# A change to a kernel

A Trainium2 kernel in raw Bass. Each change is traced through the code before it is run; then its result is given, and at the end why.

## The inputs

From the reference program:

~~~python
D_MODEL = 1024
BATCH = 1
SEQ = 256
DEPTH = 2
CHUNK = 64
Q_BLOCK = 128
RMS_EPS = 1e-6
SUBLN_EPS = 1e-5
D_MIX = D_MODEL
D_FF = 4 * D_MODEL
DA_WIDTH = D_MIX // 4
DA_V = 64
DA_HEADS = DA_WIDTH // DA_V
DA_QK = DA_V // 2
MLA_WIDTH = D_MIX // 4
MLA_V = 64
MLA_HEADS = MLA_WIDTH // MLA_V
MLA_NOPE = 64
MLA_ROPE = 32
MLA_Q_LORA = D_MODEL // 4
MLA_KV_LORA = D_MODEL // 8
ROPE_THETA = 10000.0
SSM_WIDTH = D_MIX - DA_WIDTH - MLA_WIDTH
SSM_HEAD_DIM = 64
SSM_HEADS = SSM_WIDTH // SSM_HEAD_DIM
SSM_GROUPS = 2
SSM_STATE = 64
CONV_WIDTH = 4
CONV_CH = SSM_WIDTH + 2 * SSM_GROUPS * SSM_STATE
IN_SIZES = (DA_WIDTH, DA_WIDTH, DA_WIDTH, MLA_Q_LORA, MLA_KV_LORA, MLA_ROPE, SSM_WIDTH, CONV_CH, SSM_HEADS)
D_IN = sum(IN_SIZES)
DEPTH_2 = 1
HEAD_DIM = 64
D_RWKV = D_MODEL // 2
RWKV_HEADS = D_RWKV // HEAD_DIM
DECAY_LORA = 64
ICL_LORA = 64
GATE_LORA = 128
RWKV_GN_EPS = 64e-5
D_MOBA = D_MODEL // 2
MOBA_HEADS = D_MOBA // HEAD_DIM
MOBA_BLOCK = 256
MOBA_TOPK = 3
def setup_inputs(seed=0):
    out = dict(first_inputs(seed))
    for name, value in second_inputs(seed + 1).items():
        if name != "x":
            out[name + "_2"] = value
    return out
def setup_inputs(seed=0):
    import zlib
    import numpy as np
    out = dict(_drawn_inputs(seed))
    spreads = {}
    factors = {'diff_lambda': 4.063,
     'diff_subln_g': 149.075,
     'mla_q_norm_g': 31.306,
     'mla_kv_norm_g': 28.959,
     'conv_b': 3.45,
     'ssm_norm_g': 118.792,
     'rwkv_w2_2': 4.917,
     'rwkv_a0_2': 6.912,
     'rwkv_k_k_2': 4.683,
     'rwkv_k_a_2': 3.62,
     'rwkv_ln_w_2': 4.846,
     'rwkv_ln_b_2': 8.0,
     'ssm_a_re_2': 200.0,
     'ssm_glu_b_2': 22.533,
     'gate_b_2': 4.346,
     'router_group_b_2': 8.0,
     'router_expert_b_2': 20.848,
     'ln2_b_2': 2.735,
     'ssm_a_im_2': 32.008,
     'ssm_b_re_2': 37.88,
     'ssm_b_im_2': 44.027,
     'ssm_c_re_2': 37.696,
     'ssm_c_im_2': 38.648,
     'ssm_log_dt_2': 32.568}
    for name, (base, spread) in spreads.items():
        noise = np.random.default_rng([zlib.crc32(name.encode()), seed]).standard_normal(out[name].shape)
        drawn = base * np.exp(spread * noise) if base else spread * noise
        out[name] = jnp.asarray(drawn.astype(out[name].dtype))
    for name, factor in factors.items():
        out[name] = (out[name] * factor).astype(out[name].dtype)
    return out
~~~

## The kernel

This version passes the check below. Parts that the changes do not touch are left out, as marked.

~~~python
import math
import numpy as np
import concourse.bass as bass
from concourse import mybir
from concourse.alu_op_type import AluOpType as ALU
F32 = mybir.dt.float32
F32R = mybir.dt.float32r
I32 = mybir.dt.int32
ACT = mybir.ActivationFunctionType
AX = mybir.AxisListType.X
MULT, ADD, SUB, MAX, MIN = ALU.mult, ALU.add, ALU.subtract, ALU.max, ALU.min
P = 128
# ... lines 13 to 26 left out
        self.c, self.engine, self.e, self.sem, self.count = c, engine, e, sem, 0
# ... lines 28 to 35 left out
    def wait_ge(self, *name):
        while name not in self.c.at:
            yield name
        self.wait_value(*self.c.at[name])
# ... lines 40 to 49 left out
        of = {"tensor": nc.tensor, "vector": nc.vector, "scalar": nc.scalar, "gpsimd": nc.gpsimd, "sync": nc.sync}
# ... lines 51 to 74 left out
    def of(self, *name):
        return self.place[name]
# ... lines 77 to 95 left out
    def wait_ge(self, lane, name):
        while name not in self.index:
            yield name
        n = self.index[name]
        lane.wait_value(self.full[n % RING], 16 * (n // RING + 1))
# ... lines 101 to 177 left out
        self.banks = [nc.alloc_psum_tensor(f"bank{i}", [P, 512], F32).ap() for i in range(8)]
# ... lines 179 to 190 left out
def keep_going(c, pe, bank, count):
    for _ in range(count):
        pe.e.matmul(bank[:, 0:P], c.identity, c.identity, start=True, stop=True)
# ... lines 194 to 207 left out
def split_rows(pe, bank, xT, w, width=256):
# ... lines 209 to 224 left out
    def of(self, n):
        return tuple(self.pieces[n][0](buffer) for buffer in self.pairs[n % len(self.pairs)])
# ... lines 227 to 375 left out
def ada_banks(c, g):
    return c.latent_banks if g == 2 else c.ada_banks
# ... lines 378 to 382 left out
    bank = yield from c.ada_banks.take(pe, "ada vectors", l)
# ... lines 384 to 422 left out
    bank = c.ada_banks.of("ada vectors", l)
# ... lines 424 to 513 left out
        bank = (yield from banks.take(pe, *key, k0)) if t == 0 else banks.of(*key, k0)
# ... lines 515 to 522 left out
        bank = yield from banks.take(pe, *key, k0)
# ... lines 524 to 531 left out
        bank = banks.of(*key, k0)
# ... lines 533 to 544 left out
        bank = banks.of(*key, k0)
# ... lines 546 to 607 left out
        bank = yield from c.proj_banks.take(pe, "in", l, n)
# ... lines 609 to 651 left out
    pe, banks = c.proj.pe, c.begun_banks
# ... lines 653 to 660 left out
        bank = yield from banks.take(pe, "latent q", l, t)
# ... lines 662 to 664 left out
        bank = yield from banks.take(pe, "latent kv", l, t)
# ... lines 666 to 700 left out
    act, banks = c.proj.act, c.begun_banks
# ... lines 702 to 725 left out
        bank = c.begun_banks.of("latT", l, k0)
# ... lines 727 to 987 left out
    bank = yield from c.up_banks.take(pe, "up", l, n)
# ... lines 989 to 1067 left out
        bank = yield from banks.take(pe, *key, h0)
# ... lines 1069 to 1087 left out
    pe, banks = c.diff.pe, c.diff_banks
# ... lines 1089 to 1105 left out
        bank = yield from banks.take(pe, "diff out", l, t)
# ... lines 1107 to 1113 left out
    act, banks, total = c.diff.act, c.diff_banks, s.d_total
# ... lines 1115 to 1138 left out
        bank = banks.of("diff out", l, t)[:, 0:256]
# ... lines 1140 to 1143 left out
    dve, banks, total = c.diff.dve, c.diff_banks, s.d_total
# ... lines 1145 to 1174 left out
def latent_tensor(c, s, l):
    pe, banks = c.latent.pe, c.latent_banks
# ... lines 1177 to 1208 left out
    bank = yield from banks.take(pe, *key)
# ... lines 1210 to 1216 left out
def latent_scalar(c, s, l):
    act, banks, total = c.latent.act, c.latent_banks, s.l_total
# ... lines 1219 to 1246 left out
def latent_vector(c, s, l):
    dve, banks = c.latent.dve, c.latent_banks
# ... lines 1249 to 1265 left out
    dve.e.tensor_copy(s.hT[:, 2:4, :], as_cols(banks.of("latent out", l))).then_inc(*dve.mark("yT", l, "latent"))
    dve.also("read", "latent out", l)
def state_space_tensor(c, s, l):
    pe, banks, outs = c.ssm.pe, c.ssm_banks, c.banks[2:4]
    yield from pe.wait_ge("conv", l, 5)
    for g in range(2):
        bank = yield from banks.take(pe, "bc", l, g)
# ... lines 1273 to 1278 left out
        bank = yield from banks.take(pe, "xs", l, t)
# ... lines 1280 to 1284 left out
    bank = yield from banks.take(pe, "sum col", l)
# ... lines 1286 to 1309 left out
    act, banks = c.ssm.act, c.ssm_banks
# ... lines 1311 to 1323 left out
            yield from act.wait_ge("applied", l, h - 2)
        bank, mix = banks.of("sums", l, h), s.mix[h % 2]
        for u, cols in ((0, slice(0, SEQ)), (1, slice(SEQ, SEQ + P))):
            ins = act.e.activation(mix[:, cols], bank[:, cols], ACT.Exp, bias=s.neg_sum[:, u, h:h + 1])
        ins.then_inc(*act.mark("read", "sums", l, h))
        yield STEP
def state_space_vector(c, s, l):
    dve, banks, outs = c.ssm.dve, c.ssm_banks, c.banks[2:4]
    heads = lambda v: v.rearrange("p (h e) -> p h e", h=8)
    yield STEP
    for t in range(TT):
        yield from dve.wait_ge("read", "xs", l, t)
        dve.e.tensor_tensor(heads(s.xd[:, t, :]), heads(s.xs[:, t, :]), s.dt[:, t, :].unsqueeze(2).to_broadcast([P, 8, 64]),
                            MULT).then_inc(*dve.mark("xd", l, t))
    yield STEP
    yield from dve.wait_ge("sum col", l)
    dve.e.tensor_scalar(s.neg_sum, banks.of("sum col", l)[:, 0:16].rearrange("p (t h) -> p t h", t=TT), -1.0, None, MULT).then_inc(
        *dve.mark("read", "sum col", l))
    dve.also("neg sum", l)
    yield STEP
    for h in range(8):
        mix = s.mix[h % 2]
        yield from dve.wait_ge("read", "sums", l, h)
        yield from dve.wait_ge("read", "bc", l, h // 4)
        dve.e.tensor_tensor(mix, mix, s.bc[:, h // 4, :], MULT).then_inc(*dve.mark("mixed", l, h))
        yield STEP
    yield from dve.wait_ge("applied", l, 7)
    for t in range(TT):
        out = s.work[:, t, 512:1024]
        yield from dve.wait_ge("skip", l, t)
        dve.e.tensor_tensor(out, outs[t], s.xs_d[:, t, :], ADD).then_inc(*dve.mark("read", "ssm outs", l, t))
        dve.wait_own()
        dve.e.tensor_tensor(out, out, s.z[:, t, :], MULT).then_inc(*dve.mark("ssm gated", l, t))
def skip_gpsimd(c, s, l):
    pool = c.start.pool
    for mask, dst in ((c.q_mask, s.l_qT), (c.k_mask, s.l_kT)):
        pool.wait_own()
        pool.e.tensor_copy(dst[96:98, :, :], mask[96:98, :].unsqueeze(1).to_broadcast([2, 4, SEQ])).then_inc(*pool.mark())
    pool.also("mask rows", l)
    pool.wait_own()
    heads = lambda v: v.rearrange("p (h e) -> p h e", h=8)
    for t in range(TT):
        yield from pool.wait_ge("read", "xs", l, t)
        pool.e.tensor_tensor(heads(s.xs_d[:, t, :]), heads(s.xs[:, t, :]), s.d_skip.unsqueeze(2).to_broadcast([P, 8, 64]),
                             MULT).then_inc(*pool.mark("skip", l, t))
def branch_norms_scalar(c, s, l):
    act = c.ssm.act
    act.e.activation(c.warm, c.ones[:, 0:1], ACT.Sqrt).then_inc(*act.mark())
    yield from rsqrt_scalar(act, s.d_small, "diff norm", l)
    for t in range(TT):
        yield from act.wait_ge("ssm gated", l, t)
        for g in range(2):
            cols = slice(256 * g, 256 * g + 256)
            act.wait_own()
            ins = squares_scalar(act, s.y_work[:, cols], s.y_small[:, 2 * t + g:2 * t + g + 1], s.work[:, t, 512:1024][:, cols])
        ins.then_inc(*act.mark("ssm squares", l, t))
    yield from rsqrt_scalar(act, s.y_small, "ssm norm", l)
def branch_norms_vector(c, s, l):
    dve = c.diff.dve
    yield from dve.wait_ge("diff sums", l, TT - 1)
    dve.e.tensor_scalar(s.d_small, s.d_small, 1.0 / 64, 1e-5, MULT, ADD).then_inc(*dve.mark("diff norm", l, "variance"))
    yield from rsqrt_end_vector(dve, s.d_small, "diff norm", l)
    dve.wait_own()
    for t in range(TT):
        yield from dve.wait_ge("read", "diff out", l, t)
        yh = s.work[:, t, 0:256].rearrange("p (h e) -> p h e", h=4)
        dve.e.tensor_tensor(yh, yh, s.d_small[:, 4 * t:4 * t + 4].unsqueeze(2).to_broadcast([P, 4, 64]), MULT).then_inc(*dve.mark())
        dve.wait_own()
        dve.e.tensor_tensor(yh, yh, s.subln.unsqueeze(1).to_broadcast([P, 4, 64]), MULT).then_inc(*dve.mark("diff y", l, t))
    for t in range(TT):
        yield from dve.wait_ge("ssm squares", l, t)
    dve.e.tensor_scalar(s.y_small, s.y_small, 1.0 / 256, 1e-6, MULT, ADD).then_inc(*dve.mark("ssm norm", l, "variance"))
    yield from rsqrt_end_vector(dve, s.y_small, "ssm norm", l)
    dve.wait_own()
    for t in range(TT):
        for g in range(2):
            part = s.work[:, t, 512 + 256 * g:768 + 256 * g]
            dve.e.scalar_tensor_tensor(part, part, s.y_small[:, 2 * t + g:2 * t + g + 1], s.ssm_norm[:, 256 * g:256 * g + 256], MULT,
                                       MULT).then_inc(*dve.mark("ssm y", l, t, g))
    yield from dve.wait_ge("diff yT", l, 0)
# ... lines 1404 to 1411 stand in the diff
    yield from row_transposes_tensor(c, c.ssm.pe, c.ssm_banks, s.work[:, :, 512:1024], 4, "ssm yT", l)
def first_block_memory(c):
    mem = c.mem.part()
    c.causal, c.q_mask, c.k_mask = mem.new("causal", TT, SEQ), mem.new("q_mask", SEQ), mem.new("k_mask", SEQ)
    c.before, c.early_rows, c.late_keys = (mem.new(name, P) for name in ("before", "early_rows", "late_keys"))
    rope_memory(c, mem)
    c.layers = []
    for l in range(DEPTH):
        s = State()
        s.hT, s.lambda_init = c.hT, 0.8 - 0.6 * math.exp(-0.3 * l)
        s.vec, s.mod = mem.new(f"vec{l}", V_ROWS), mem.new(f"mod{l}", 48)
        s.in_scale_m, s.in_scale_f = mem.new(f"in_scale_m{l}", 8), mem.new(f"in_scale_f{l}", 8)
        s.gate_m, s.gate_f = mem.new(f"gate_m{l}", D), mem.new(f"gate_f{l}", D)
        c.layers.append(s)
    c.work, c.junk_at = mem.new("work", TT, D), mem.at
    c.junk = [mem.new(f"junk{n}", D) for n in range(2)]
    c.small, c.sums, c.warm = mem.new("small", 2, TT), mem.new("sums", 2, TT, 2), mem.new("warm", 1)
    ada_size = P + D + 2 * SLOT + 8
    ada = mem.part(ada_size)
    for l, s in enumerate(c.layers):
        again = lambda: Region(c, ada.end - ada_size, ada.end)
        modulation_memory(c, s, l, again())
        mixer_memory(c, s, l, mem.part())
        mem = Region(c, ada.end, mem.end)
        mlp_memory(c, s, l, mem.part())
        again = Region(c, ada.end, mem.end)
        s.out_pair = again.split(f"out_in{l}", KT, SEQ)
        again = Region(c, s.mlp_later_at, mem.end)
        s.out_highs = [again.new(f"out_weights{l}_{n}", KT, SEQ, dtype=F32R) for n in range(4)]
        mem = Region(c, ada.end, mem.end)
        pieces = layer_pieces(c.a, l)
        s.ada_pieces, s.out_pieces = pieces["ada"], pieces["out"]
        s.in_weights = Pairs(c, c.proj, ("in", l), pieces["in"], s.in_pairs)
        s.mlp_weights = Pairs(c, c.mlp, ("mlp", l), pieces["mlp"], s.mlp_pairs)
ATTENTION = ("ssm", "diff", "latent")
def first_block_tensor(c):
    ada = modulation_tensor(c, c.layers[0], 0)
    yield from some_steps(ada, 1)
    for t in range(TT):
        yield from turned_rows_tensor(c.rows.pe, c.row_banks, c.work, t, ("mixer norm", 0, "rows"), "mixer in", 0)
    keep_going(c, c.rows.pe, c.banks[4], 26)
    yield from some_steps(ada, KT)
    keep_going(c, c.rows.pe, c.banks[4], 15)
    for l, s in enumerate(c.layers):
        if l:
            yield from c.rows.pe.wait_ge("mod", l, 0)
            keep_going(c, c.rows.pe, c.banks[7], 13)
            for t in range(TT):
                yield from turned_rows_tensor(c.rows.pe, c.turn_banks, c.work, t, ("mixer norm", l, "rows"), "mixer in", l)
            keep_going(c, c.rows.pe, c.banks[7], 12)
            yield from meet(c, "tensor", l - 1, "mlp")
        yield from weave(projections_tensor(c, s, l), in_turn(ada, 9, 1), begun_tensor(c, s, l))
# ... lines 1464 to 1469 stand in the diff
        keep_going(c, c.out.pe, c.banks[4], 18)
        yield from turned[1]
        keep_going(c, c.out.pe, c.banks[4], 8)
        yield from meet(c, "tensor", l, "out")
        beside = []
        if l + 1 < DEPTH:
            ada = modulation_tensor(c, c.layers[l + 1], l + 1)
            beside = [every_other(ada, 2 * KT)]
        else:
            ada = iter(())
        for k in (4, 6):
            yield from c.mlp.pe.wait_ge("read", "mlp in", l, k)
        yield from c.mlp.pe.wait_ge("read", "mlp in", l, 0)
        yield from c.mlp.pe.wait_ge("read", "mlp in", l, 2)
        yield from weave(mlp_tensor(c, s, l), *beside)
    for t in range(TT):
        yield from turned_rows_tensor(c.rows.pe, c.turn_banks, c.x, t, ("mlp out norm", DEPTH - 1, "x"), "x cols")
    keep_going(c, c.rows.pe, c.banks[7], 10)
    yield from meet(c, "tensor", DEPTH - 1, "mlp")
def first_block_vector(c):
    dve = c.rows.dve
    s = c.layers[0]
    ada = modulation_vector(c, s, 0, s.ada_pieces)
    yield from some_steps(ada, 2)
    yield from first_norm_vector(c, dve)
    yield from some_steps(ada, KT - 1)
    for l, s in enumerate(c.layers):
        yield from s.in_weights.low(0)
        yield from dve.wait_ge("in scale m", l)
        yield from modulated_cols_vector(c, dve, c.turn_banks if l else c.row_banks, s.hT, s.h_pair, s.in_scale_m, s.mod[:, 0:8], "mixer in", l)
        yield from weave(projections_vector(c, s, l), in_turn(ada, 9, 1), begun_vector(c, s, l))
        yield from meet(c, "vector", l, "rows", "proj", but=("gpsimd",))
        yield from weave(state_space_vector(c, s, l), diff_vector(c, s, l), latent_vector(c, s, l), ada)
        yield from branch_norms_vector(c, s, l)
        dve = c.ssm.dve
        yield from dve.wait_ge("ssm yT", l, 0)
        dve.e.tensor_copy(s.hT[:, 4:6, :], as_cols(c.ssm_banks.of("ssm yT", l, 0))).then_inc(*dve.mark("read", "ssm yT", l, 0))
        yield from meet(c, "vector", l, "ada", *ATTENTION)
        yield from out_split_vector(c, c.out, ("out", l), s.hT, s.out_pair, s.out_highs)
        yield from out_end_vector(c, s, l)
        yield from meet(c, "vector", l, "out")
        yield from c.mlp.dve.wait_ge("in scale f", l)
        yield from modulated_cols_vector(c, c.mlp.dve, c.row_banks, s.hT, s.mlp_pair, s.in_scale_f, s.mod[:, 24:32], "mlp in", l)
        yield from s.mlp_weights.low(1)
        beside = []
        if l + 1 < DEPTH:
            s1 = c.layers[l + 1]
            ada = modulation_vector(c, s1, l + 1, s1.ada_pieces)
            beside = [every_other(ada, 2 * KT)]
        else:
            ada = iter(())
        yield from weave(mlp_vector(c, s, l), *beside)
        yield from mlp_end_vector(c, s, l)
        yield from meet(c, "vector", l, "mlp")
def first_block_scalar(c):
    act = c.rows.act
    positions_scalar(c)
    s = c.layers[0]
    ada = modulation_scalar(c, s, 0)
    yield from some_steps(ada, 1)
    yield from first_norm_scalar(c, act)
    yield from rope_tables_scalar(c)
    yield from some_steps(ada, KT)
    for l, s in enumerate(c.layers):
        yield from s.in_weights.high(0)
        yield from act.wait_ge("in scale m", l)
        yield from modulated_cols_scalar(c, act, c.turn_banks if l else c.row_banks, s.hT, s.h_pair, s.in_scale_m, s.mod[:, 0:8], "mixer in", l)
        yield from weave(projections_scalar(c, s, l), in_turn(ada, 9, 1), begun_scalar(c, s, l))
        yield from meet(c, "scalar", l, "rows", "proj", but=("gpsimd",))
        yield from weave(state_space_scalar(c, s, l), diff_scalar(c, s, l), latent_scalar(c, s, l), ada)
        yield from branch_norms_scalar(c, s, l)
        act = c.ssm.act
        yield from act.wait_ge("ssm yT", l, 2)
        act.e.activation(s.hT[:, 6:8, :], as_cols(c.ssm_banks.of("ssm yT", l, 2)), ACT.Copy).then_inc(*act.mark("read", "ssm yT", l, 2))
        yield from meet(c, "scalar", l, "ada", *ATTENTION)
        act = c.rows.act
        yield from out_split_scalar(c, c.out, ("out", l), s.hT, s.out_pair, s.out_highs)
        yield from out_end_scalar(c, s, l)
        yield from meet(c, "scalar", l, "out")
        yield from modulated_cols_scalar(c, c.mlp.act, c.row_banks, s.hT, s.mlp_pair, s.in_scale_f, s.mod[:, 24:32], "mlp in", l)
# ... lines 1550 to 1734 left out
        bank = yield from c.side_banks.take(pe, "in 2", n)
# ... lines 1736 to 1752 left out
        bank = c.side_banks.of("in 2", n)
# ... lines 1754 to 1765 left out
def gates_tensor(c, s, pe, banks, branch, spaces=0):
# ... lines 1767 to 1770 left out
        bank, w = (yield from banks.take(pe, *name)), c.ring.view(name)
# ... lines 1772 to 1781 left out
def gates_scalar(c, s, act, banks, branch, gates, spaces=0):
# ... lines 1783 to 1799 left out
def add_branch_tensor(c, s, pe, banks, branch, yT):
    yield from pe.wait_ge("branch", branch)
    for half in range(2):
# ... lines 1803 to 1806 left out
        for k in (0, 2):
            bank = yield from banks.take(pe, *name, k)
            product_cols(pe, bank, yT, w[:, :, k * P:(k + 2) * P], 4).then_inc(*pe.mark(*name, k))
# ... lines 1810 to 1852 left out
    bank = yield from banks.take(pe, *key, "totals")
# ... lines 1854 to 1861 left out
        bank = yield from banks.take(pe, *key, "spread", k0)
# ... lines 1863 to 1873 left out
        bank = yield from banks.take(pe, *key, k)
        pe.e.matmul(bank, c.head_sum, flat4(src[:, k:k + 2, :]), start=True, stop=True).then_inc(*pe.mark(*key, k))
def lora_tensor(c, s, k):
    pe, banks = c.rw.pe, c.rw_banks
    for which, r0 in (("decay", 0), ("icl", 64)):
        bank = yield from banks.take(pe, "rw", which, k)
        pe.e.matmul(bank[:, 0:SEQ], s.lora_w[r0:r0 + 64, k * P:(k + 1) * P], s.low[r0:r0 + 64, :], start=True,
                    stop=True).then_inc(*pe.mark("rw", which, k))
    bank = yield from banks.take(pe, "rw", "gate", k)
    pe.e.matmul(bank[:, 0:SEQ], s.g2[:, k * P:(k + 1) * P], s.gate_in, start=True, stop=True).then_inc(*pe.mark("rw", "gate", k))
def lora_scalar(c, s, k):
    act, banks = c.rw.act, c.rw_banks
# ... lines 1886 to 1892 left out
    pe, banks = c.rw.pe, c.rw_banks
# ... lines 1894 to 1937 left out
    dve, banks = c.rw.dve, c.rw_banks
# ... lines 1939 to 1985 left out
    dve.e.tensor_tensor(s.rw_work, s.run, s.logw, SUB).then_inc(*dve.mark("rw log", "before"))
# ... lines 1987 to 2026 left out
        bank = yield from banks.take(pe, *key, h0)
# ... lines 2028 to 2040 left out
    pe, banks, I, tok = c.rw.pe, c.rw_banks, c.identity, slice(t * P, (t + 1) * P)
    for name in SCAN_ROWS:
        src = {"bend": s.bend, "kend": s.kend, "v": s.v_cols}.get(name)
        bank = yield from banks.take(pe, "scan", t, name)
# ... lines 2045 to 2050 left out
        bank = yield from banks.take(pe, "scan", t, "G", h)
        pe.e.matmul(bank[:, 0:2 * P], s.b[hs, k, tok], s.AR[hs, k, t, :], start=True, stop=True)
        pe.e.matmul(bank[:, 2 * P:4 * P], s.k[hs, k, tok], s.AR[hs, k, t, :], start=True, stop=True).then_inc(*pe.mark("scan", t, "G", h))
        bank = yield from banks.take(pe, "scan", t, "N1", h)
# ... lines 2055 to 2077 left out
        bank = yield from banks.take(pe, *key("X"), h0)
# ... lines 2079 to 2087 left out
    bank = yield from banks.take(pe, *key("AK"))
# ... lines 2089 to 2100 left out
    bank = yield from banks.take(pe, *key("R2"))
# ... lines 2102 to 2104 left out
    bank = yield from banks.take(pe, *key("Y0"))
# ... lines 2106 to 2114 left out
        bank = yield from banks.take(pe, *key("step", n))
# ... lines 2116 to 2120 left out
        bank = yield from banks.take(pe, *key("gain", n))
# ... lines 2122 to 2134 left out
        bank = yield from banks.take(pe, *key("chunk", n))
# ... lines 2136 to 2142 left out
        bank = yield from banks.take(pe, *key("y", e))
# ... lines 2144 to 2152 left out
    act, banks = c.rw.act, c.rw_banks
# ... lines 2154 to 2191 left out
    dve, banks, I = c.rw.dve, c.rw_banks, c.identity
# ... lines 2193 to 2274 left out
    pe, banks = c.rw.pe, c.rw_banks
# ... lines 2276 to 2291 left out
def rwkv_output_vector(c, s):
    dve, banks, work, yT = c.rw.dve, c.rw_banks, flat_work(s), s.rw_yT
    col = lambda name, k: s.v[name][:, k:k + 1]
    dve.also("rw mean", "squares")
    for k in range(0, 4, 2):
        yield from dve.wait_ge("rw mean", k)
        dve.wait_own()
        dve.e.scalar_tensor_tensor(yT[:, k:k + 2, :], as_cols(banks.of("rw mean", k)), -1.0 / 64, yT[:, k:k + 2, :], MULT, ADD).then_inc(
# ... lines 2300 to 2302 left out
    dve.e.tensor_tensor(work, yT, yT, MULT).then_inc(*dve.mark("rw var", "squares"))
# ... lines 2304 to 2310 left out
    for k in range(0, 4, 2):
        yield from dve.wait_ge("rw var", "spread", k)
        dve.e.tensor_tensor(yT[:, k:k + 2, :], yT[:, k:k + 2, :], as_cols(banks.of("rw var", "spread", k)), MULT).then_inc(
            *dve.mark("read", "rw var", "spread", k))
    dve.wait_own()
    for k in range(4):
        ins = dve.e.tensor_scalar(yT[:, k, :], yT[:, k, :], col("rwkv_ln_w_2", k), col("rwkv_ln_b_2", k), MULT, ADD)
    ins.then_inc(*dve.mark())
    dve.wait_own()
    dve.e.tensor_tensor(yT, yT, s.bonus, ADD).then_inc(*dve.mark())
    dve.wait_own()
    dve.e.tensor_tensor(yT, yT, s.rw_gate, MULT).then_inc(*dve.mark("branch", 0))
# ... lines 2323 to 2329 left out
    pe, banks, k = c.side.pe, c.side_banks, h0 // 2
# ... lines 2331 to 2357 left out
    dve, banks, k = c.side.dve, c.side_banks, h0 // 2
# ... lines 2359 to 2408 left out
    pe, banks = c.side.pe, c.side_banks
# ... lines 2410 to 2413 left out
        bank = yield from banks.take(pe, *name)
# ... lines 2415 to 2441 left out
        bank = yield from banks.take(pe, "s5 in", part, side)
# ... lines 2443 to 2445 left out
        for side, bank in enumerate(sides):
# ... lines 2447 to 2450 left out
    pe, banks = c.side.pe, c.side_banks
# ... lines 2452 to 2456 left out
        bank = yield from banks.take(pe, "s5 T", n)
# ... lines 2458 to 2474 left out
        bank = yield from banks.take(pe, "s5 out", part)
# ... lines 2476 to 2516 left out
    act, banks = c.side.act, c.side_banks
# ... lines 2518 to 2557 left out
def s5_vector(c, s):
    dve, banks, u, yT = c.side.dve, c.side_banks, s.u, s.s5_yT
# ... lines 2560 to 2643 left out
    dve.e.tensor_tensor(yT, s.glu[0], s.glu[1], MULT).then_inc(*dve.mark("branch", 2))
# ... lines 2645 to 2663 left out
    pe, banks = c.side.pe, c.side_banks
# ... lines 2665 to 2673 left out
    act, banks = c.side.act, c.side_banks
# ... lines 2675 to 2686 left out
    dve, banks = c.side.dve, c.side_banks
# ... lines 2688 to 2719 left out
    s.r_work, s.r_e, s.both, s.place = (mem.new(name, TT, 32) for name in ("r_work", "r_e", "r_both", "r_place"))
# ... lines 2721 to 2728 left out
    s.slot_index, s.earlier, s.late = mem.new("slot_index", BLOCKS), mem.new("earlier", P), mem.new("r_late", BLOCKS - 1)
# ... lines 2730 to 2791 left out
def route_tensor(c, s):
    pe, banks = c.tail.pe, c.row_banks
    bank = yield from banks.take(pe, "logits")
# ... lines 2795 to 2798 left out
    keep_going(c, pe, c.banks[7], 22)
    yield from pe.wait_ge("pairs")
    yield from pe.wait_ge("route constants")
    bank = yield from banks.take(pe, "places")
# ... lines 2803 to 2808 left out
    keep_going(c, pe, c.banks[7], 34)
# ... lines 2810 to 2812 left out
    bank = yield from banks.take(pe, "slot weights")
# ... lines 2814 to 2820 left out
        bank = yield from banks.take(pe, "gather", k)
# ... lines 2822 to 2827 left out
        bank = yield from banks.take(pe, "slot T", b0)
# ... lines 2829 to 2833 left out
    keep_going(c, pe, c.banks[7], 15)
# ... lines 2835 to 2840 left out
    act, banks = c.tail.act, c.row_banks
# ... lines 2842 to 2871 left out
    dve, banks = c.tail.dve, c.row_banks
# ... lines 2873 to 2934 left out
    bank = c.row_banks.of("places")
# ... lines 2936 to 3162 left out
def second_block_tensor(c, s):
# ... lines 3164 to 3170 left out
    keep_going(c, pe, c.banks[4], 11)
# ... lines 3172 to 3200 left out
        banks = [out_bank(c, t, half) for half in range(2)]
# ... lines 3202 to 3214 left out
def make_stages(c):
# ... lines 3216 to 3218 left out
    c.ssm, c.diff, c.latent = (Stage(c, name, "tensor vector scalar") for name in ATTENTION)
# ... lines 3220 to 3227 left out
    c.ssm_banks, c.diff_banks, c.latent_banks = Banks(c, 0, 1), Banks(c, 4, 5), Banks(c, 6, 7)
# ... lines 3229 to 3267 left out
    before, stands = None, {}
# ... lines 3269 to 3271 left out
        before = now
# ... lines 3273 to 3307 left out
~~~

## The check

Each version is built for the chip and then run in the instruction-level simulator with its race detector on. The run must end, and the outputs must be finite and agree with the reference within bounds. A version can fail by a data race, a semaphore race, a deadlock, NaN or inf, wrong values, a read of memory that it has not written, or a refusal by the build. The simulator fills memory that was never written with NaN and refuses most reads of bytes that still belong to an earlier tile. The race detector takes semaphore waits and drains, with what follows from them, as order. Queue order serves between TensorE's matmuls and transposes, except in the row-tile case below; on another engine it does not order a compute instruction's write after an earlier compute instruction's read, whatever the distance. It also counts as data races, when nothing orders them, two engines on one PSUM bank and 32-partition quadrant, reads included; two matmuls from different row tiles of one tiling mode into one bank and quadrant; and two Pool instructions in which different Q7 cores both read or both write the same 16 partitions, the cores being counted from each operand's start partition. A wait on an engine's compute instruction covers its earlier compute instructions. Most reads of SBUF or PSUM bytes last written under another tensor's name are refused, padding included.

## Change 1, to the kernel above

~~~diff
--- before.py
+++ after.py
@@ -1404,8 +1404,11 @@
     dve.e.tensor_copy(s.hT[:, 0:2, :], as_cols(c.diff_banks.of("diff yT", l, 0))).then_inc(*dve.mark("yT", l, "diff"))
     dve.also("read", "diff yT", l, 0)
 def branch_norms_tensor(c, s, l):
+    yield from c.diff.pe.wait_ge("yT", l, "latent")
+    keep_going(c, c.diff.pe, c.latent_banks.of("latent out", l), 15)
     yield from c.diff.pe.wait_ge("diff y", l, TT - 1)
     yield from row_transposes_tensor(c, c.diff.pe, c.diff_banks, s.work[:, :, 0:256], 2, "diff yT", l)
+    keep_going(c, c.diff.pe, c.latent_banks.of("latent out", l), 6)
     for t in range(TT):
         for g in range(2):
             yield from c.ssm.pe.wait_ge("ssm y", l, t, g)
@@ -1464,6 +1467,7 @@
         yield from meet(c, "tensor", l, "rows", "proj", but=("gpsimd",))
         yield from weave(state_space_tensor(c, s, l), diff_tensor(c, s, l), latent_tensor(c, s, l), ada)
         yield from branch_norms_tensor(c, s, l)
+        keep_going(c, c.diff.pe, c.latent_banks.of("latent out", l), 4)
         yield from meet(c, "tensor", l, "ada", *ATTENTION)
         turned = [turned_rows_tensor(c.out.pe, c.row_banks, c.work, t, ("mlp norm", l, "rows"), "mlp in", l) for t in range(TT)]
         yield from out_rows_tensor(c, c.out, ("out", l), s.hT, s.out_pieces, turned[0], s.out_pair, s.out_highs)
~~~

### Trace

1. Hunks in order.
 - `branch_norms_tensor`, top: adds a TensorE wait on `("yT", l, "latent")`, then 15 matmuls into columns 0:128 of the bank that held "latent out" (6 or 7, from `Banks(c, 6, 7)`).
 - Same function, after the "diff yT" transposes: 6 more into that bank.
 - `first_block_tensor`: 4 more after `branch_norms_tensor`, before `meet(c, "tensor", l, "ada", *ATTENTION)`.
 - No new tile, tag or semaphore; only waits and unmarked matmuls.

2. Operands. `keep_going` issues `pe.e.matmul(bank[:, 0:P], c.identity, c.identity, start=True, stop=True)`. `of` returns `self.place[name]`, and the printed `as_cols(banks.of("latent out", l))` shows it to be one bank AP; `banks` are `[P, 512]` F32. The output is 128 fp32 columns, 512 bytes, inside a 2 KiB bank. TensorE writes PSUM, and identity is in SBUF and was already read by the first `keep_going` on `c.banks[4]` before layer 0's mixer. The operands are legal and written. Each matmul has start=True, so no stale value is accumulated.

3. Does the name exist when `of` runs? `c.latent_banks.of("latent out", l)` comes after `weave(..., latent_tensor, ada)` has been exhausted on the tensor side. The vector side reads the same key, and the first new call also stands after a wait on that vector read. No missing key follows.

4. Can the new wait hang? The producer is `dve.e.tensor_copy(s.hT[:, 2:4, :], as_cols(banks.of("latent out", l))).then_inc(*dve.mark("yT", l, "latent"))`, in `latent_vector`. That sits in the vector weave, before `branch_norms_vector`. The copy depends on "latent out", which TensorE has issued earlier. The new wait precedes only "diff yT", "ssm yT" and what follows, none of which feeds the latent copy. For l = 0 and l = 1 the key carries l, so a layer 0 mark cannot stand in for layer 1. The existing wait on "diff y" needs the DVE to leave the weave anyway. No cycle.

5. Semaphore order: a `c.diff.pe` lane waits on a value incremented by the latent stage's DVE lane. The wait stands before the tensor's `meet` naming all of `ATTENTION`, so any reuse past that meeting has the wait behind it. The lane code is left out, but no printed line adds another increment. Closed as far as printed.

6. Write after read: does the first filler hit the bank while the DVE reads it? The tensor_copy is the reading instruction and carries the increment itself, so its completion is what TensorE waits for. The Trainium skill's PSUM page says any two engines on one bank × quadrant collide and that the guard's increment goes on the engine instruction or on a drain; the first is the form here. The later 6 and 4 are on the same queue after the wait, so they are covered too.

7. Does another tenant hold that bank? `dve.also("read", "latent out", l)` frees it for a later `take`. `ada_banks(c, g)` returns `c.latent_banks` when g == 2, and `ada` runs in the same weave. If ada took this bank after "latent out", the fillers could overwrite it or meet its reader. If ada took it earlier, the take of "latent out" had to see it read; if ada sits in the other bank, nothing touches it. `latent_tensor` has a take near its end, and ada starts before the weave (`some_steps`, `in_turn(ada, 9, 1)`), so ada's g == 2 take looks earlier; the deciding lines are left out. This stays a possibility without a printed line behind it.

8. Other writers between the three groups: "diff yT" uses one of banks 4 and 5, "ssm yT" uses 0 and 1; the SSM outs, which use 2 and 3, are written before the first group. `branch_norms_vector` and `branch_norms_scalar` read only SBUF plus those "yT" banks. `turned` and `out_rows_tensor` come after the meet. No printed access to 6 or 7 interleaves.

9. After the meet, a later tenant of the bank is first written by TensorE, in queue order behind the fillers. Its reader waits on that later matmul, which covers earlier ones; the tensor page says matmuls complete in program order. The unmarked fillers therefore leave no open write. The consumed values are safe: hT[:, 2:4] was copied before the fillers, so results do not change.

10. Weighing: the riskiest access is the first filler against the DVE copy, closed by the new wait on `("yT", l, "latent")`. The one residual risk is a late ada tenant of banks 6 and 7, which could show as a PSUM data race. The forecast is a pass.

Verdict before the run: it passes the check (chance of passing: 77 in 100).

### Result

The version passed the check. It also gave the right result on a Trainium2 chip.

## Why change 1 passed

A near version failed with a data race:

~~~text
PsumBankConflict: PSUM bank conflict (core 0): DVE READ(bank3) and the earlier PE WRITE(bank3) both use PSUM bank 3, partitions 0-31, and nothing orders them: the earlier instruction is PE instruction #814 and engine DVE is only synchronized with PE instructions through #801.
Prior Instruction I-2216 :  PE Matmult out=[dt.float32@bank3_set:[[512, 128], [1, 128]]] in=[dt.float32@identity_set:[[128, 128], [1, 128]], dt.float32@identity_set:[[128, 128], [1, 128]]] start_tensor_calc=True stop_tensor_calc=True tile_size=(128, 128) tile_position=(0, 0) 
[cut]
~~~

From that version to this one:

~~~diff
--- before.py
+++ after.py
@@ -1405,8 +1405,9 @@
     dve.also("read", "diff yT", l, 0)
 def branch_norms_tensor(c, s, l):
-    keep_going(c, c.diff.pe, c.banks[3], 15)
+    yield from c.diff.pe.wait_ge("yT", l, "latent")
+    keep_going(c, c.diff.pe, c.latent_banks.of("latent out", l), 15)
     yield from c.diff.pe.wait_ge("diff y", l, TT - 1)
     yield from row_transposes_tensor(c, c.diff.pe, c.diff_banks, s.work[:, :, 0:256], 2, "diff yT", l)
-    keep_going(c, c.diff.pe, c.banks[3], 6)
+    keep_going(c, c.diff.pe, c.latent_banks.of("latent out", l), 6)
     for t in range(TT):
         for g in range(2):
@@ -1467,5 +1468,5 @@
         yield from weave(state_space_tensor(c, s, l), diff_tensor(c, s, l), latent_tensor(c, s, l), ada)
         yield from branch_norms_tensor(c, s, l)
-        keep_going(c, c.diff.pe, c.banks[3], 4)
+        keep_going(c, c.diff.pe, c.latent_banks.of("latent out", l), 4)
         yield from meet(c, "tensor", l, "ada", *ATTENTION)
         turned = [turned_rows_tensor(c.out.pe, c.row_banks, c.work, t, ("mlp norm", l, "rows"), "mlp in", l) for t in range(TT)]
~~~

The easiest place to break is the first of the 15 fillers, since TensorE leaves its weave while VectorE may still be reading PSUM. In this version the fillers go to the bank of "latent out". The VectorE reader of "latent out" is `dve.e.tensor_copy(s.hT[:, 2:4, :], as_cols(banks.of("latent out", l))).then_inc(*dve.mark("yT", l, "latent"))`. The added `yield from c.diff.pe.wait_ge("yT", l, "latent")` makes TensorE wait for exactly that instruction's increment.

The near version sent the fillers to `c.banks[3]` with no wait before the first group. Bank 3 is the second of `outs = c.banks[2:4]`, which VectorE reads in `dve.e.tensor_tensor(out, outs[t], s.xs_d[:, t, :], ADD)`. That is likely the read in the message: it names an identity-by-identity PE write to bank3 (#814), with DVE synchronized with PE only through #801, 13 short. The two had no order, and the filler could also overwrite the SSM sum before it was read.

The deciding rule, that two engines on one bank and quadrant must be ordered, is in the PSUM page and the message.

The trace in hindsight. The forecast was right. Step 6 held: the read carries the increment that TensorE waits for.

Step 7 rested on left-out lines: the tenancy of `c.latent_banks` through `ada_banks` was guessed as "looks earlier". Step 5 leaned on unseen lane code, and step 9 on unseen later takes. The pass shows that the checker met no conflict there in this run, without showing which line prevents it.

Step 8 placed the SSM outs in banks 2 and 3, which is likely why bank 3 failed in the near version; in this version no added filler goes there.

To carry over. When filler matmuls are added to a PSUM bank, find that bank's last reader on each other engine and check that TensorE is ordered after it before the first filler, for instance by a wait on an increment attached to that read or to a later compute instruction or drain of that engine.
